# A change to a kernel

A Trainium2 kernel in Tile. Each change is traced through the code before it is run; then its result is given, and at the end why.

## The inputs

From the reference program:

~~~python
D_MODEL = 1024
BATCH = 1
SEQ = 1024
DEPTH = 1
SSM_WIDTH = D_MODEL // 2
SSM_GROUP = 16
SSM_GROUPS = SSM_WIDTH // SSM_GROUP
SSM_STATE = 64
N_HEADS = 8
HEAD_DIM = 64
ATTN_WIDTH = N_HEADS * HEAD_DIM
KV_DIM = HEAD_DIM
IDX_HEADS = 4
IDX_DIM = 64
INDEX_TOPK = 256
Q_BLOCK = 128
N_BRANCH = 2
D_FF = -(-8 * D_MODEL // (3 * 256)) * 256
RMS_EPS = 1e-6
DT_MIN = 1e-3
DT_MAX = 1e-1
IN_SIZES = (SSM_WIDTH, ATTN_WIDTH, KV_DIM, KV_DIM, IDX_HEADS * IDX_DIM, IDX_DIM, IDX_HEADS, N_BRANCH * D_MODEL)
IN_COLS = sum(IN_SIZES)
IN_SPLITS = tuple(int(s) for s in np.cumsum(IN_SIZES)[:-1])
DEPTH_2 = 2
SSD_HEAD_DIM = 64
SSD_WIDTH = D_MODEL
SSD_HEADS = SSD_WIDTH // SSD_HEAD_DIM
SSD_GROUPS = 4
SSD_STATE = 128
SSD_CONV = 4
SSD_CHUNK = 128
SSD_CONV_CH = SSD_WIDTH + 2 * SSD_GROUPS * SSD_STATE
DA_QK_DIM = 64
DA_V_DIM = 128
DA_HEADS = D_MODEL // DA_V_DIM
DA_QK_WIDTH = DA_HEADS * 2 * DA_QK_DIM
DA_WIDTH = DA_HEADS * DA_V_DIM
REL_BUCKETS = 32
REL_MAX_DIST = 128
def setup_inputs(seed=0):
    out = dict(first_inputs(seed))
    for name, value in second_inputs(seed + 1).items():
        if name != "x":
            out[name + "_2"] = value
    return out
def setup_inputs(seed=0):
    import zlib
    import numpy as np
    out = dict(_drawn_inputs(seed))
    spreads = {}
    factors = {'norm1_g': 3.127,
     'A_re': 8.0,
     'B_re': 3.105,
     'B_im': 3.172,
     'C_re': 3.15,
     'C_im': 3.205,
     'b_glu': 8.0,
     'q_norm_g': 8.0,
     'k_norm_g': 8.0,
     'idx_k_norm_g': 6.019}
    for name, (base, spread) in spreads.items():
        noise = np.random.default_rng([zlib.crc32(name.encode()), seed]).standard_normal(out[name].shape)
        drawn = base * np.exp(spread * noise) if base else spread * noise
        out[name] = __import__('jax').numpy.asarray(drawn.astype(out[name].dtype))
    for name, factor in factors.items():
        out[name] = (out[name] * factor).astype(out[name].dtype)
    return out
~~~

## The kernel

This version passes the check below. Parts that the changes do not touch are left out, as marked.

~~~python
import math
from contextlib import ExitStack
from itertools import chain
import concourse.bass as bass
import concourse.tile as tile
from concourse import mybir
F32 = mybir.dt.float32
F32R = mybir.dt.float32r
I32 = mybir.dt.int32
I16 = mybir.dt.int16
U16 = mybir.dt.uint16
BF16 = mybir.dt.bfloat16
# ... lines 13 to 15 left out
PSUM = bass.MemoryType.PSUM
DRAM = bass.MemoryType.DRAM
P = 128
T = 1024
D = 1024
NT = T // P
H2 = 512
EPS = 1e-6
NEG = -1.0e30
# ... lines 25 to 31 stand in the diff
FIRST = 0.63
AIM = 249
OUT = -2.0 ** 101
# ... lines 35 to 42 stand in the diff
    def __init__(self, nc, pool):
        self.nc, self.pool = nc, pool
        self.units, self.keys = [], {}
        self.wide, self.wide_pool, self.pair = {}, None, None
        self.raw, self.parts = {}, {}
        self.pos = 0
        self.limit = 1 << 30
    def add(self, key, w, r0, nk, c0, m):
        self.keys[key] = len(self.units)
        self.units.append((key, w, r0, nk, c0, m))
# ... lines 53 to 56 left out
        t = self.pool.tile([P, 8, P], F32, name="wraw", tag="wraw", bufs=2)
# ... lines 58 to 60 left out
    def split(self, i):
# ... lines 62 to 64 left out
        if key in self.wide and self.wide_pool is None:
# ... lines 66 to 68 left out
        if key in self.wide:
# ... lines 70 to 73 left out
            self.nc.scalar.activation(hi, t, AF.Copy)
# ... lines 75 to 77 left out
        hi = self.pool.tile([P, 8, P], F32R, name="whi", tag="whi", bufs=2)
        lo = self.pool.tile([P, 8, P], F32R, name="wlo", tag="wlo", bufs=2)
        self.nc.scalar.activation(hi[:, :nk, :m], t[:, :nk, :m], AF.Copy)
# ... lines 81 to 108 left out
class Seven:
# ... lines 110 to 124 left out
        self.slot = -1
# ... lines 126 to 128 left out
    def load(self):
        while len(self.raws) < len(self.groups):
# ... lines 131 to 134 left out
            if self.second(g) and self.raw_pool is None:
# ... lines 136 to 141 left out
                    t = self.wp.tile([P, 8, P], F32, name="wraw", tag="wraw", bufs=2)
                self.nc.sync.dma_start(t, w[:, c0 + i * P:c0 + (i + 1) * P].rearrange("(k p) m -> p k m", p=P))
                ts += [t[:, 0:4], t[:, 4:8]]
            self.raws.append(ts)
# ... lines 146 to 157 left out
    def split(self, v, p):
        if isinstance(p, tuple) and p[2]:
            self.w.append(self.kept.pop((v, p[:2])))
# ... lines 161 to 170 left out
        if p == 4:
            self.nc.scalar.activation(hi, a[3], AF.Copy, scale=-1.0)
# ... lines 173 to 176 left out
        self.w.append((hi, lo))
# ... lines 178 to 195 left out
        for _ in range(n):
# ... lines 197 to 218 left out
HALF = (slice(0, H2), slice(H2, T))
def drive(spine, *sides):
    live = [[g, r, 0.0] for g, r in sides]
    for _ in spine:
        for s in live:
            if s[0] is None:
                continue
            s[2] += 1.0
            while s[0] is not None and s[2] >= s[1]:
                s[2] -= s[1]
                if next(s[0], StopIteration) is StopIteration:
                    s[0] = None
    for s in live:
        if s[0] is not None:
            for _ in s[0]:
                pass
def part(g, n):
    for _ in range(n):
        if next(g, StopIteration) is StopIteration:
            return
        yield
# ... lines 240 to 246 stand in the diff
class Body:
    def __init__(self, tc, ctx, ins, out, general=False):
        self.tc, self.nc, self.ctx, self.I = tc, tc.nc, ctx, ins
        self.out, self.general = out[0], general
        self.cp = ctx.enter_context(tc.tile_pool(name="const", bufs=1))
        self.wp = ctx.enter_context(tc.tile_pool(name="w", bufs=1))
        self.pd = ctx.enter_context(tc.tile_pool(name="pd", bufs=3, space=PSUM))
        self.px = ctx.enter_context(tc.tile_pool(name="px", bufs=2, space=PSUM))
        self.po = ctx.enter_context(tc.tile_pool(name="po", bufs=1, space=PSUM))
        self.dram = ctx.enter_context(tc.tile_pool(name="dram", bufs=1, space=DRAM))
        self.ws = Weights(self.nc, self.wp)
        self.later = []
    def psd(self):
        return self.pd.tile([P, H2], F32, name="psd", tag="d")
    def psx(self):
        return self.px.tile([P, T], F32, name="psx", tag="x")
    def pso(self):
        return self.po.tile([P, 4, P], F32, name="po", tag="o")
    def mm(self, *a, **k):
        self.nc.tensor.matmul(*a, **k)
    def tr(self, out, in_, part=0):
        n = in_.shape[0]
        self.nc.tensor.transpose(out, in_, self.ident[part:part + n, part:part + n])
    def rsqrt(self, pool, out, ss, n, tag, eps=None):
# ... lines 271 to 274 left out
        if eps is None:
# ... lines 276 to 280 left out
        for _ in range(3):
# ... lines 282 to 286 left out
    def consts(self):
        nc, cp, I = self.nc, self.cp, self.I
        self.load_x(0)
        self.tables("natural_log_exp_and_others")
        self.ident = cp.tile([P, P], F32, name="ident")
        nc.gpsimd.memset(self.ident, 0.0)
        nc.gpsimd.affine_select(self.ident, self.ident, pattern=[[-1, P]], compare_op=ALU.not_equal,
# ... lines 294 to 307 left out
        tiles = [rows, rows2, rows3]
        self.col = {}
        def put(tile_, r, name, src, n):
# ... lines 311 to 315 left out
        put(rows3, 0, "norm1", v(I["norm1_g"][0]), 8)
        self.cols = [cp.tile([P, t.shape[0]], F32, name=f"cols{i}") for i, t in enumerate(tiles)]
        ps = self.psx()
        self.tr(ps[:, :8], rows3)
# ... lines 320 to 323 left out
        r = put(rows, 0, "norm2", v(I["norm2_g"][0]), 8)
        r = put(rows, r, "nw0", v(I["norm_w_2"][0]), 8)
        r = put(rows, r, "nw1", v(I["norm_w_2"][1]), 8)
        r = put(rows, r, "final", v(I["final_norm_w_2"]), 8)
        r = put(rows, r, "ssdn", v(I["ssd_norm_w_2"][0]), 8)
        r = put(rows, r, "conv_b", v(I["conv_b_2"][0]), 16)
        r = put(rows, r, "D", v(I["D_skip"][0]), 4)
        r = put(rows, r, "b_glu", v(I["b_glu"][0]), 4)
        r = put(rows, r, "hgn", v(I["hgrn_norm_w_2"][0]), 1)
        r = put(rows, r, "subln", v(I["subln_w_2"][0]), 1)
        for name, src in (("qn", "q_norm_g"), ("kn", "k_norm_g"), ("kin", "idx_k_norm_g")):
# ... lines 335 to 338 left out
        r = put(rows, r, "lb0", v(I["hgrn_lower_bounds_2"][0]), 16)
        nrow = put(rows, r, "lb1", v(I["hgrn_lower_bounds_2"][1]), 16)
        r = 0
        for k in range(4):
            r = put(rows2, r, f"cw{k}", v(I["conv_w_2"][0, k]), 16)
        r = put(rows2, r, "A_re", I["A_re"][0].rearrange("(a b) n -> a (b n)", b=2), 16)
        nrow2 = put(rows2, r, "A_im", I["A_im"][0].rearrange("(a b) n -> a (b n)", b=2), 16)
        def turn():
            for _ in range(CONSTS):
                yield
            ps = self.psx()
            self.tr(ps[:, :nrow], rows[:nrow])
            self.tr(ps[:, 512:512 + nrow2], rows2[:nrow2])
            nc.vector.tensor_copy(self.cols[0][:, :nrow], ps[:, :nrow])
            nc.vector.tensor_copy(self.cols[1][:, :nrow2], ps[:, 512:512 + nrow2])
        self.later.append(turn())
# ... lines 355 to 357 left out
    def go_on(self):
        self.later = [g for g in self.later if next(g, StopIteration) is not StopIteration]
    def dense_half(self, key, parts, h, xhi, xlo, evac):
        s = h if isinstance(h, slice) else HALF[h]
        ps = self.psd()[:, :s.stop - s.start]
        for pi, ((whi, wlo, nk, m), k0) in enumerate(parts):
            for k in range(nk):
                hi, lo = xhi[:, k0 + k, s], xlo[:, k0 + k, s]
                last = pi == len(parts) - 1 and k == nk - 1
                self.mm(ps[:m], whi[:, k, :m], hi, start=(pi == 0 and k == 0), stop=False)
                self.mm(ps[:m], whi[:, k, :m], lo, start=False, stop=False)
                self.mm(ps[:m], wlo[:, k, :m], hi, start=False, stop=last)
                if k % 4 == 3:
                    self.go_on()
                    if not last:
# ... lines 373 to 380 left out
    def dense_turned(self, keys, xhi, xlo, evac):
        for key in keys:
            whi, wlo, nk, _ = self.ws.get(key)
        for t in range(0, NT, 2):
            ps = self.psd()
            for i in range(2):
                s = slice((t + i) * P, (t + i + 1) * P)
# ... lines 388 to 404 left out
    def split2(self, hi, lo, src, scale=None):
        nc = self.nc
        if scale is None:
            nc.scalar.activation(hi, src, AF.Copy)
            nc.vector.tensor_sub(lo, src, hi.bitcast(F32))
        else:
            nc.scalar.activation(hi, src, AF.Copy, scale=scale)
            nc.vector.scalar_tensor_tensor(lo, src, scale, hi.bitcast(F32), op0=ALU.mult, op1=ALU.subtract)
    def load_split(self, hi, lo, src, scale=None):
        raw = lo.bitcast(F32)
        self.nc.scalar.dma_start(raw, src)
        self.split2(hi, lo, raw, scale)
class Block1(Body):
    def pool(self, name, side=None, **k):
        kw = {"name": name, "bufs": 1, "reuse_waits": "tile"}
        if side is not None:
            kw["side"] = side
        kw.update(k)
        return self.tc.tile_pool(**kw)
    def load_x(self, h):
        for i in range(4 * h, 4 * h + 4):
            t = self.xin.tile([P, D], F32, name="xt", tag="xt", bufs=NT)
            self.nc.sync.dma_start(t, self.I["x"][0][i * P:(i + 1) * P, :])
            self.xt.append(t)
    def norm_in(self, h, hhi, hlo):
        nc, xp = self.nc, self.xin
        xt = self.xt[4 * h:4 * h + 4]
        for i0 in range(0, 4, 2):
            ss = xp.tile([P, 2], F32, name="ss", tag="ss", bufs=4)
            rs = xp.tile([P, 2], F32, name="rs", tag="rs", bufs=4)
            for i in range(2):
                sq = xp.tile([P, D], BF16, name="sq", tag="sq", bufs=1)
                nc.scalar.activation(sq, xt[i0 + i], AF.Square, accum_out=ss[:, i:i + 1])
            self.rsqrt(xp, rs, ss, D, f"n{i0}")
            for i in range(2):
                x, r = xt[i0 + i], rs[:, i:i + 1]
                if SCALE[h][i0 + i] == "A":
                    nc.scalar.activation(x, x, AF.Copy, scale=r)
                else:
                    (nc.gpsimd if SCALE[h][i0 + i] == "P" else nc.vector).tensor_scalar(x, x, r, None, op0=ALU.mult)
        yield
        for k in range(0, 8, 2):
            ps = self.psx()
            for e in range(2):
                for i in range(4):
                    self.tr(ps[:, e * H2 + i * P:e * H2 + (i + 1) * P], xt[i][:, (k + e) * P:(k + e + 1) * P])
                self.split2(hhi[:, k + e, HALF[h]], hlo[:, k + e, HALF[h]], ps[:, HALF[e]], self.c("norm1", k + e))
            yield
    def k_norm(self, pool, kf, g, put, wait, v=None, vt=None, a=0):
        nc = self.nc
        r = slice(a, a + 64)
        sq = pool.tile([P, H2], F32, name="hsq", tag="hsq", bufs=1)[r]
# ... lines 457 to 462 stand in the diff
            nc.vector.tensor_copy(vt, px[:, :256])
        yield
        px = self.pso().rearrange("p a b -> p (a b)")
        for i in range(4):
            self.mm(px[:, i:i + 1], sq[:, i * P:(i + 1) * P], self.ones[r, 0:1], start=True, stop=True)
        rs = pool.tile([P, 4], F32, name="krs", tag="krs", bufs=2)
        self.rsqrt(pool, rs, px[:, 0:4], 64, "kr")
        for _ in range(wait):
            yield
        px = self.pso().rearrange("p a b -> p (a b)")
        for i in range(4):
            self.mm(px[r, i * P:(i + 1) * P], rs[:, i:i + 1].to_broadcast([P, 64]), self.ident, start=True, stop=True)
        nc.vector.scalar_tensor_tensor(kf, kf, g[r], px[r], op0=ALU.mult, op1=ALU.mult)
        put(kf)
    def stack(self, dst, src, a):
        nc = self.nc
        nc.scalar.activation(dst[a:a + 64], src, AF.Copy)
        nc.vector.tensor_sub(dst[64 - a:128 - a], src, dst[a:a + 64].bitcast(F32))
    def stack_swapped(self, dst, src, a, first):
        nc = self.nc
        nc.scalar.activation(dst[64 - a:128 - a], src, AF.Copy)
# ... lines 484 to 495 left out
    def s5_params(self, cp):
        nc, I = self.nc, self.I
        with self.pool("s5p", "left") as tp:
# ... lines 499 to 548 left out
            nc.vector.reciprocal(den, den)
# ... lines 550 to 561 left out
        nc.vector.tensor_reduce(self.mask16, self.ident.rearrange("p (a b) -> p b a", b=16), axis=AX.X, op=ALU.add)
    def s5_setup(self, pool, half):
        nc, I = self.nc, self.I
        G, g0 = 8, half * 8
        gs = slice(g0, g0 + G)
# ... lines 567 to 580 left out
        ps = self.psx()
        for o in range(2):
            for q in range(2):
                self.tr(ps[:, (o * 2 + q) * P:(o * 2 + q + 1) * P], craw[:, o, q])
        pv = ps[:, :512].rearrange("n (o a b p) -> n o a b p", o=2, a=G, b=2)
        for b in range(2):
            r = slice(b * 64, b * 64 + 64)
# ... lines 588 to 591 left out
        cfb = [self.cf[:, o, gs][:, :, None].to_broadcast([P, G, 16]) for o in range(2)]
# ... lines 593 to 595 left out
        for b in range(2):
            r = slice(b * 64, b * 64 + 64)
# ... lines 598 to 600 left out
        def pwb(o):
            return self.pw[:, o, gs][:, :, :, None].to_broadcast(sh)
        def ccb(o):
            return cc[:, o][:, :, None, :].to_broadcast(sh)
# ... lines 605 to 610 left out
        for _ in range(S5W[0]):
            yield
        psk = self.psx()
# ... lines 614 to 630 left out
        def prb(o):
            return self.pwr[:, o, gs][:, :, :, None].to_broadcast(sh)
        def btb(o):
            return bt[:, o][:, :, None, :].to_broadcast(sh)
# ... lines 635 to 640 left out
        for _ in range(S5W[1]):
            yield
        self.bpt = bpt = pool.tile([P, 2, G, P], F32, name="bpt", tag="C")
        for ri in range(2):
            ps = self.psx()
            for g in range(G):
                self.tr(ps[:, g * P:(g + 1) * P], bp[:, ri, g].rearrange("n j p -> n (j p)"))
            nc.scalar.activation(bpt[:, ri].rearrange("q g n -> q (g n)"), ps, AF.Copy)
            yield
    def s5_run(self, pool, half, ud, ys):
        nc = self.nc
        G, gs = 8, slice(half * 8, half * 8 + 8)
        U = pool.tile([P, 16, P], F32, name="U", tag="B0")
        for f in range(2):
            ut = pool.tile([P, T], F32, name="uT", tag="A")
            nc.sync.dma_start(ut, ud[half * 2 + f])
            ps = self.psx()
            for j in range(8):
                self.tr(ps[:, j * P:(j + 1) * P], ut[:, j::8])
            tm = pool.tile([P, 8, 8, 16], F32, name="tm", tag="ut")
            nc.scalar.activation(tm.rearrange("c g j p -> c j g p"),
                                 ps.rearrange("c (j g p) -> c j g p", j=8, g=8), AF.Copy)
            yield
            ps = self.psx()
            for g in range(8):
                self.tr(ps[:, g * P:(g + 1) * P], tm[:, g].rearrange("c j p -> c (j p)"))
            nc.scalar.activation(U[:, f * 8:(f + 1) * 8].rearrange("q g c -> q (g c)"), ps, AF.Copy)
# ... lines 668 to 670 left out
        for q in range(2):
            ps = self.psx()
            for g in range(4 * q, 4 * q + 4):
                for ri in range(2):
                    for b in range(2):
                        r = slice(b * 64, b * 64 + 64)
                        c0 = (ri * 4 + g % 4) * P
                        self.mm(ps[r, c0:c0 + P], self.bpt[:, ri, g, r], U[:, 2 * g + b], start=True, stop=True)
            nc.scalar.activation(S[:, :, 4 * q:4 * q + 4, 1:129],
                                 ps.rearrange("n (r g c) -> n r g c", r=2, g=4), AF.Copy)
# ... lines 681 to 688 left out
        def axpy(outr, outi, inr, ini, k, shape):
            wr = self.bw[:, 0, gs, k][:, :, None].to_broadcast(shape)
            wi = self.bw[:, 1, gs, k][:, :, None].to_broadcast(shape)
# ... lines 692 to 695 left out
            v.tensor_mul(t[0], inr, wr)
            g.tensor_tensor(t[2], inr, wi, op=ALU.mult)
            v.tensor_mul(t[1], ini, wi)
            g.tensor_tensor(t[3], ini, wr, op=ALU.mult)
            v.tensor_add(outr, outr, t[0])
            g.tensor_tensor(outi, outi, t[2], op=ALU.add)
            v.tensor_sub(outr, outr, t[1])
# ... lines 703 to 719 stand in the diff
            ps = self.psx()
            yb = pool.tile([P, 8, P], F32, name="yb", tag="ut")
            for b in range(2):
                r = slice(b * 64, b * 64 + 64)
                for gl in range(4):
                    g = f * 4 + gl
                    o = ps[:, b * H2 + gl * P:b * H2 + (gl + 1) * P]
# ... lines 727 to 734 left out
            ps = self.psx()
            for j in range(8):
                self.tr(ps[:, j * P:(j + 1) * P], yb[:, j])
            ys(half * 2 + f, ps.rearrange("f (j c) -> f j c", j=8))
            yield
    def idx_scores(self, pool, isc, off, qis, kis, wit, sums=None):
        nc = self.nc
        for i in range(2, NT):
            S = (i + 1) * P
            dst = isc[:, off[i]:off[i] + S]
            for hd in range(4):
                ps = self.psx()
# ... lines 747 to 756 left out
                elif hd == 3 and sums is not None:
                    nc.vector.scalar_tensor_tensor(dst, rl[:, :S], w, dst, op0=ALU.mult, op1=ALU.add,
                                                   accum_out=sums[:, 0, i - 2:i - 1])
                    sq = pool.tile([P, T], BF16, name="isq", tag="isq", bufs=1)
                    nc.scalar.activation(sq[:, :S], dst, AF.Square, accum_out=sums[:, 1, i - 2:i - 1])
# ... lines 762 to 767 left out
    def select_near(self, pool, isc, off, mb, moff, sums, tab):
        nc, v = self.nc, self.nc.vector
        nq = NT - 2
# ... lines 771 to 787 left out
        v.tensor_mul(step, pw, dev[:, None, :].to_broadcast([P, ROUNDS, nq]))
# ... lines 789 to 819 left out
        v.tensor_tensor(w8, w8, cnt[:, :, None].to_broadcast([P, nq, 8]), op=ALU.is_equal)
# ... lines 821 to 827 left out
        for q in range(nq):
# ... lines 829 to 835 left out
            last = 0.0
            for n0, c0 in enumerate(range(0, S, H2)):
# ... lines 838 to 840 left out
                v.tensor_tensor_scan(rk[:, :n], e, e, last, op0=ALU.add, op1=ALU.max)
                v.scalar_tensor_tensor(e, rk[:, :n], d[:, q:q + 1], e, op0=ALU.is_le, op1=ALU.mult,
                                       accum_out=ties[:, n0, q:q + 1])
                last = rk[:, n - 1:n]
            v.tensor_tensor(gt, gt, eq, op=ALU.add)
            nc.scalar.activation(dst, gt, AF.Identity, scale=-NEG, bias=neg[:, 0:1])
# ... lines 847 to 851 left out
    def select(self, pool, isc, off, mb, moff):
        nc, v = self.nc, self.nc.vector
        nq, nd = NT - 2, SEL_DVE
# ... lines 855 to 868 left out
        for q in range(nq):
            s = slice(off[q + 2], off[q + 2] + (q + 3) * P)
            keys.append(hk[:, s])
            half.append(isc[:, s].bitcast(U16).rearrange("p (n h) -> p n h", h=2))
# ... lines 873 to 905 left out
        for q in range(nq):
            lo, up = temp(q, "rk"), temp(q, "eq")
            nc.scalar.activation(lo, half[q][:, :, 0], AF.Identity, scale=sg[:, 0, q:q + 1], bias=sg[:, 1, q:q + 1])
# ... lines 909 to 919 left out
        for q in range(nq):
# ... lines 921 to 928 left out
            last = 0.0
            for c0 in range(0, S, H2):
# ... lines 931 to 933 left out
                v.tensor_tensor_scan(rk[:, :n], e, e, last, op0=ALU.add, op1=ALU.max)
                v.scalar_tensor_tensor(e, rk[:, :n], cnt[:, q:q + 1], e, op0=ALU.is_le, op1=ALU.mult)
                last = rk[:, n - 1:n]
            v.tensor_tensor(gt, gt, eq, op=ALU.add)
            nc.scalar.activation(dst, gt, AF.Identity, scale=-NEG, bias=neg[:, 0:1])
            yield
    def attend(self, pool, qd, kst, vt, qrs, mb, moff, yatd):
        nc = self.nc
        def scores(hp, i):
            S = (i + 1) * P
            p = pool.tile([P, 2, T], F32, name="p", tag="p", bufs=2)
            sm = pool.tile([P, 8], F32, name="sm", tag="sm", bufs=4)
            for e in range(2):
                ps = self.psx()
                for v in range(2):
                    for c0 in range(0, S, H2):
                        n = max(256, min(H2, S - c0))
                        self.mm(ps[:, c0:c0 + n], qst[:, e, i * P:(i + 1) * P], kst[:, v, c0:c0 + n],
                                start=(v == 0), stop=(v == 1), skip_group_check=True)
# ... lines 953 to 965 stand in the diff
                n = min(4, i + 1 - t0)
                ps = self.psx()
                for t in range(n):
                    for e in range(2):
                        self.tr(ps[:, (t * 2 + e) * P:(t * 2 + e + 1) * P], p[:, e, (t0 + t) * P:(t0 + t + 1) * P])
                pt = pool.tile([P, 4, 2, P], F32, name="pt", tag="pt", bufs=2)
                dst = pt[:, :n].rearrange("s t e q -> s (t e q)")
                if t0 == 0:
                    nc.scalar.activation(dst, ps[:, :n * 256], AF.Copy)
                else:
# ... lines 976 to 996 stand in the diff
            nc.sync.dma_start(qf, qd[hp])
# ... lines 998 to 1004 stand in the diff
                yield
# ... lines 1006 to 1019 stand in the diff
        w_in = I["w_in"][0]
        order = [("ki", 1408, 68), ("qi0", 1152, 128), ("qi1", 1280, 128)]
        order += [(f"u{m}", m * P, P) for m in range(4)]
        order += [("kv", 1024, 128)]
        order += [(f"q{m}", 512 + m * P, P) for m in range(4)]
        gates = [(f"gs{m}", 1476 + m * P, P) for m in range(8)] + [(f"ga{m}", 2500 + m * P, P) for m in range(8)]
        for key, c0, m in order + gates[:GATES]:
# ... lines 1027 to 1052 left out
        self.prjq = self.esq.enter_context(self.pool("prjq", "left"))
        self.xin = self.esn.enter_context(self.pool("xin", "left"))
        self.xt = []
    def block1(self):
        nc, I, ws = self.nc, self.I, self.ws
# ... lines 1058 to 1060 left out
        for _ in part(norm, 3):
# ... lines 1062 to 1066 left out
        yatd = self.dram.tile([4, P, T], F32, name="yatd")
        outer, pp, esq, qp = self.outer, self.prj, self.esq, self.prjq
        kst = outer.tile([P, 2, T], F32R, name="kst")
        vt = outer.tile([P, NT, 64], F32, name="vt")
        qrs = outer.tile([P, 2, NT, 8], F32, name="qrs")
        wit = outer.tile([P, NT, 4], F32, name="wit")
        moff = [P * i * (i + 1) // 2 for i in range(NT + 1)]
        mb = outer.tile([P, moff[NT]], BF16, name="mb")
# ... lines 1075 to 1079 left out
        off = [0, 0] + [moff[i] - moff[2] for i in range(2, NT)]
# ... lines 1081 to 1084 left out
        qss = qp.tile([P, NT, 8], F32, name="qss")
        def ev_idx(key, h, ps):
            s = slice(h * H2, h * H2 + H2)
            if key == "ki":
                kf = qp.tile([P, H2], F32, name="kif", tag="qn", bufs=2)
                nc.scalar.activation(kf[0:68], ps[0:68], AF.Copy)
                def put(kn):
                    self.stack(kis[:, 0, s], kn, 0)
                    self.stack_swapped(kis[:, 1, s], kn, 0, kis[:, 0, s])
                def rest():
                    pw = self.pso().rearrange("p a b -> p (a b)")
                    for i in range(4):
                        self.tr(pw[:, i * 4:(i + 1) * 4], kf[64:68, i * P:(i + 1) * P], 64)
                    nc.vector.tensor_scalar(wit[:, 4 * h:4 * h + 4].rearrange("p a b -> p (a b)"), pw[:, :16], 0.0625,
                                            None, op0=ALU.mult)
                    yield from self.k_norm(qp, kf[0:64], self.c("kin"), put, WAIT[0])
                self.later.append(rest())
# ... lines 1102 to 1105 left out
        drive(self.dense_pair(["ki", "qi0"], hhi, hlo, ev_idx), (norm, TUNE[0]))
        self.esn.close()
        gqk = qp.tile([P, 1], F32, name="gqk")
        nc.vector.tensor_mul(gqk, self.c("qn"), self.c("kn"))
        kk = qp.tile([P, H2], F32, name="kk")
        self.s5_params(self.s5c)
        esi = ExitStack()
        isc = esi.enter_context(self.pool("isc", "left")).tile([P, moff[NT] - moff[2]], F32, name="isc")
        for _ in self.dense(["qi1"], hhi, hlo, ev_idx):
            pass
        sums = tab = None
        if not self.general:
            sums = qp.tile([P, 2, NT - 2], F32, name="sums")
            tab = qp.tile([P, I["search"].shape[1]], F32, name="tab")
            nc.sync.dma_start(tab, I["search"])
        scores = self.idx_scores(xp, isc, off, qis, kis, wit, sums)
        def ev_prj(key, h, ps):
            s = slice(h * H2, h * H2 + H2)
            if key[0] == "u":
                u = pp.tile([P, H2], F32, name="u", tag="ga", bufs=2)
                nc.scalar.activation(u, ps, AF.Copy)
                nc.sync.dma_start(ud[int(key[1:])][:, s], u)
            elif key == "kv":
# ... lines 1129 to 1135 stand in the diff
                    self.stack_swapped(kst[:, 1 - h, s], kn, a, kst[:, h, s])
                self.later.append(self.k_norm(qp, kf, gqk, put, WAIT[1], vf[64:128],
                                              vt[:, 4 * h:4 * h + 4].rearrange("p a b -> p (a b)"), a))
            elif key[0] == "q":
                m = int(key[1:])
                qn = qp.tile([P, H2], F32, name="qn", tag="qn", bufs=2)
                nc.scalar.activation(qn, ps, AF.Copy)
                nc.sync.dma_start(qd[m][:, s], qn)
                sq = qp.tile([P, H2], F32, name="hsq", tag="hsq", bufs=1)
                nc.scalar.activation(sq, ps, AF.Square)
                def rest():
                    yield
                    yield
                    px = self.pso().rearrange("p a b -> p (a b)")
                    for i in range(4):
                        self.mm(px[:, 2 * i:2 * i + 2], sq[:, i * P:(i + 1) * P], self.blk[:, 0:P:64], start=True, stop=True)
                    nc.vector.tensor_copy(qss[:, 4 * h:4 * h + 4, 2 * m:2 * m + 2], px[:, :8].rearrange("p (i e) -> p i e", i=4))
                    if key == "q3" and h == 1:
                        self.rsqrt(qp, qrs[:, 0].rearrange("p i e -> p (i e)"), qss.rearrange("p i e -> p (i e)"), 64, "qr")
                        nc.vector.tensor_scalar(qrs[:, 1], qrs[:, 0], -0.125, None, op0=ALU.mult)
                        nc.vector.tensor_scalar(qrs[:, 0], qrs[:, 0], 0.125, None, op0=ALU.mult)
                self.later.append(rest())
        for _ in scores:
# ... lines 1159 to 1162 left out
        if self.general:
# ... lines 1164 to 1172 left out
        def ev_rest(key, h, ps):
            if key[0] != "g":
                return ev_prj(key, h, ps)
            s = slice(h * H2, h * H2 + H2)
# ... lines 1177 to 1179 left out
            nc.scalar.activation(g, ps, AF.Tanh, scale=0.5)
# ... lines 1181 to 1191 left out
        drive(self.dense([f"u{m}" for m in range(4)] + rest, hhi, hlo, ev_rest), (sel, TUNE[1]), (part(s5, S5N), TUNE[2]))
        while self.later:
# ... lines 1194 to 1199 left out
        att = self.attend(ap, qd, kst, vt, qrs, mb, moff, yatd)
# ... lines 1201 to 1212 left out
        for _ in part(spine, TUNE[11]):
            pass
        drive(spine, (weave(att, s5_end(), TUNE[8]), TUNE[3]))
# ... lines 1216 to 1223 left out
        def ev_glu(key, h, ps):
            m = int(key[3:])
            s = slice(h * H2, h * H2 + H2)
            sg = pp.tile([P, H2], F32, name="sg", tag="ga", bufs=2)
            nc.scalar.activation(sg, ps, AF.Tanh, scale=0.5, bias=hbg[:, m:m + 1])
# ... lines 1229 to 1232 left out
        for _ in self.dense([f"glu{m}" for m in range(4)], yhi, ylo, ev_glu):
# ... lines 1234 to 1238 left out
        def fill():
            for f in range(4):
                for s in HALF:
                    self.load_split(yahi[:, f, s], yalo[:, f, s], yatd[f][:, s])
# ... lines 1243 to 1245 left out
        def ev_mrg(key, h, ps):
            m = int(key[2:])
            s = slice(h * H2, h * H2 + H2)
# ... lines 1249 to 1276 left out
        with self.pool("xld", "right") as xl:
            def ev_wo(key, h, ps):
                m = int(key[2:])
                s = HALF[h]
                xc = xl.tile([P, 4, P], F32, name="xc", tag="xc", bufs=3)
                nc.scalar.dma_start(xc, I["x"][0][h * H2:(h + 1) * H2, m * P:(m + 1) * P].rearrange("(i p) d -> p i d", p=P))
                def rest():
                    yield
                    pt = self.psx()
                    for i in range(4):
                        self.tr(pt[:, i * P:(i + 1) * P], xc[:, i])
                    t = xh[m] = rp.tile([P, H2], F32, name=f"xh{m}", tag=f"xh{m}")
                    nc.scalar.activation(t, pt[:, :H2], AF.Copy)
# ... lines 1290 to 1292 left out
                self.later.append(rest())
            for h in range(2):
                for _ in self.dense([f"wo{m}" for m in range(8)], mhi, mlo, ev_wo, (h,), ("", "'")[h]):
                    pass
                if h == 0:
                    self.later.append(self.norm_first(rp, xh, "norm2", x))
                else:
                    sev.feed(8)
            while self.later:
# ... lines 1302 to 1306 left out
        def new(name, bufs=1):
            return fp.tile([P, H2], F32, name=name, tag=name, bufs=bufs)
        wait = []
        def store(g, i, j):
            wait.append((hd[g // 2 * 2 + i][:, HALF[j]], sil.pop((g // 2, i, j))))
        def stores():
            while wait:
                nc.sync.dma_start(*wait.pop(0))
        def ev_up(g, p, bank):
            b = st.setdefault(g, {})
            v, gate, pair = nc.vector, g % 2 == 0, g // 2
            if isinstance(p, tuple):
                r, k, j = p
                if k == 0 and bank is None:
                    b[r, j] = self.psd()
                elif k == 1 and bank is not None:
# ... lines 1323 to 1331 left out
            if bank is None:
# ... lines 1333 to 1346 left out
            if p == 1:
                b["p1"] = new("p1", 2)
                nc.scalar.activation(b["p1"], bank, AF.Copy)
# ... lines 1350 to 1360 left out
            elif p == 5:
                stores()
                b["p5"] = new("p5")
                nc.scalar.activation(b["p5"], bank, AF.Copy)
# ... lines 1365 to 1394 left out
        with self.pool("ffd", "right") as fp:
# ... lines 1396 to 1399 left out
            def fill(n, a):
                p0, p1 = parts[n]
                for s in HALF:
# ... lines 1403 to 1407 left out
            def ev_dn(key, h, ps):
                p0, m = (int(x) for x in key[2:].split("_"))
                s = HALF[h]
# ... lines 1411 to 1440 left out
    def norm_scale(self, pool, h):
        ps = self.pso().rearrange("p a b -> p (a b)")
# ... lines 1443 to 1447 left out
        pb = self.psx()
# ... lines 1449 to 1504 left out
    def square_acc(self, pool, acc, x, m, s):
# ... lines 1506 to 1508 left out
        else:
            sq = pool.tile([P, H2], F32, name="sq", tag="sq", bufs=1)[:, :s.stop - s.start]
# ... lines 1511 to 1527 left out
class Block2(Block1):
    def even_setup(self):
        nc, I, cp, ws = self.nc, self.I, self.cp, self.ws
# ... lines 1531 to 1550 left out
    def ssd(self, uhi, ulo):
        nc, I = self.nc, self.I
# ... lines 1553 to 1573 left out
        live = {}
# ... lines 1575 to 1649 left out
            at = tp.tile([P, P], F32, name="at")
            v.tensor_copy(at, ps[:, 0:P])
            nc.sync.dma_start(acd, at)
        def group(g):
# ... lines 1654 to 1709 left out
            def values(c, sc, ce, st):
                cs = slice(c * P, c * P + P)
                po = self.pso()
                for t in range(2):
                    for e in range(2):
                        h = 2 * t + e
                        o = po[e * 64:e * 64 + 64, t]
                        self.mm(o, X[:, c, h], sc[:, h], start=True, stop=(c == 0))
                        if c:
                            self.mm(o, st[:, h], ce[:, h], start=False, stop=True)
                y = sp.tile([P, 2, P], F32, name="y", tag="y", bufs=2)
                for t in range(2):
                    v.scalar_tensor_tensor(y[:, t], xs[t][:, cs], dcol[:, 2 * g + t:2 * g + t + 1], po[:, t],
                                           op0=ALU.mult, op1=ALU.add)
                    nc.gpsimd.tensor_tensor(y[:, t], y[:, t], sz[t][:, cs], op=ALU.mult)
                q2 = sp.tile([P, 2, P], F32, name="q2", tag="q2", bufs=2)
                nc.scalar.activation(q2, y, AF.Square)
                if g == 0:
                    v.tensor_add(acc[:, cs], q2[:, 0], q2[:, 1])
                else:
                    v.tensor_add(acc[:, cs], acc[:, cs], q2[:, 0])
                    v.tensor_add(acc[:, cs], acc[:, cs], q2[:, 1])
                nc.sync.dma_start(yad[2 * g:2 * g + 2, :, cs].rearrange("t p l -> p t l"), y)
            st = last = None
            for c in range(8):
# ... lines 1735 to 1739 left out
                last, st = (c, sc, ce, st), sn
# ... lines 1741 to 1755 left out
        def end():
            yield from side
            es.close()
            px = self.pso().rearrange("p a b -> p (a b)")
# ... lines 1760 to 1770 left out
    def bias_rows(self, tp):
        nc, v, rb = self.nc, self.nc.vector, self.I["rel_bias_2"]
# ... lines 1773 to 1797 left out
        nc, I = self.nc, self.I
# ... lines 1799 to 1814 left out
    def diff_head(self, pool, h, live, ybd):
        nc = self.nc
        v = nc.vector
        qs, ks, vt, sg = live.pop(f"q{h}"), live.pop(f"k{h}"), live.pop(f"v{h}"), live.pop(f"g{h}")
# ... lines 1819 to 1821 left out
        sm = pool.tile([P, 6, 8], F32, name="dsm", tag="dsm", bufs=2)
# ... lines 1823 to 1835 left out
        def softmax(i, p):
            S = (i + 1) * P
            v.tensor_scalar(sm[:, 0:2, i:i + 1], sm[:, 0:2, i:i + 1], -0.125, None, op0=ALU.mult)
            for c in range(2):
                nc.scalar.activation(p[:, c, :S], p[:, c, :S], AF.Exp, bias=sm[:, c, i:i + 1], scale=0.125,
                                     accum_out=sm[:, 2 + c, i:i + 1])
            r = sm[:, 4, i:i + 1]
            v.reciprocal(r, sm[:, 3, i:i + 1])
            v.scalar_tensor_tensor(r, r, self.lam, sm[:, 2, i:i + 1], op0=ALU.mult, op1=ALU.mult)
            v.scalar_tensor_tensor(p[:, 0, :S], p[:, 1, :S], r, p[:, 0, :S], op0=ALU.mult, op1=ALU.add)
        def turn(i, p):
            S = (i + 1) * P
            ps = self.psx()
            for t in range(i + 1):
                self.tr(ps[:, t * P:(t + 1) * P], p[:, 0, t * P:(t + 1) * P])
            pt = pool.tile([P, 8, P], F32, name="pt", tag="pt", bufs=2)
            n0 = (i + 2) // 2 * P
            ptf = pt.rearrange("p t q -> p (t q)")
            nc.scalar.activation(ptf[:, :n0], ps[:, :n0], AF.Copy)
            if S > n0:
                v.tensor_copy(ptf[:, n0:S], ps[:, n0:S])
            return pt
        def values(i, pt):
            po = self.pso()
            for t in range(i + 1):
                self.mm(po[:, 0], pt[:, t], vt[:, t], start=(t == 0), stop=(t == i))
            sq = pool.tile([P, P], F32, name="osq", tag="osq", bufs=2)
            nc.scalar.activation(sq, po[:, 0], AF.Square, accum_out=sm[:, 5, i:i + 1])
            v.tensor_copy(oo[:, i], po[:, 0])
        ps, pts = {}, {}
# ... lines 1866 to 1889 left out
        ps = self.psx()
# ... lines 1891 to 1893 left out
        v.scalar_tensor_tensor(yb, ps, self.subw, sg, op0=ALU.mult, op1=ALU.mult)
        nc.sync.dma_start(ybd[h], yb)
        yield
    def even(self):
# ... lines 1898 to 1921 left out
        live = {}
        def ev(key, h, ps):
# ... lines 1924 to 1938 left out
            elif n == "v":
                if h == 0:
                    live[nm] = pool.tile([P, 8, P], F32, name="vt", tag="vt")
                vf = pool.tile([P, H2], F32, name="vf", tag="vf", bufs=1)
                nc.scalar.activation(vf, ps, AF.Copy)
                vt = live[nm]
                def rest():
                    px = self.psx()
# ... lines 1947 to 1994 left out
        def last():
# ... lines 1996 to 2016 left out
        for _ in self.dense([f"eo1_{m}" for m in range(8)], b1[0], b1[1], ev_o1):
# ... lines 2018 to 2032 left out
class Block3(Block2):
# ... lines 2034 to 2063 left out
    def hgrn_head(self, pool, h, live, yod):
        nc, v = self.nc, self.nc.vector
        kt, qt, vt, sg, gam = (live.pop(f"{n}{h}") for n in ("kt", "qt", "vt", "sg", "gam"))
        am = self.am[h % 2]
        ps = self.psx()
# ... lines 2069 to 2073 left out
        ps = self.psx()
# ... lines 2075 to 2083 left out
        ps = self.psx()
# ... lines 2085 to 2098 left out
        for q in range(2):
            po = self.pso()
# ... lines 2101 to 2106 left out
            sq = pool.tile([P, 4, P], F32, name="osq", tag="osq")
# ... lines 2108 to 2115 left out
        ps = self.psx()
# ... lines 2117 to 2122 left out
    def odd(self):
# ... lines 2124 to 2131 left out
        hp = es.enter_context(self.pool("hgrn", "right"))
# ... lines 2133 to 2145 left out
        live = {}
# ... lines 2147 to 2202 left out
        def spine(h):
            if h % 2 == 0:
                vt = hp.tile([P, 8, 2, P], F32, name="vt", tag="vt", bufs=2)
# ... lines 2206 to 2212 left out
                def ev_vf(key, hf, ps):
                    vf = hv.tile([P, H2], F32, name="vf", tag="vf", bufs=2)
                    nc.scalar.activation(vf, ps, AF.Copy)
                    px = self.psx()
# ... lines 2217 to 2238 left out
        def last():
# ... lines 2240 to 2253 left out
        ps = self.psx()
# ... lines 2255 to 2267 left out
    def exact_heads(self):
# ... lines 2269 to 2273 left out
        with self.pool("exact", "right") as xp:
# ... lines 2275 to 2280 left out
            vt = xp.tile([P, P], F32, name="vt")
            e = xp.tile([P, P], F32, name="e")
            x = xp.tile([P, P], F32, name="x")
            with tc.For_i(0, 16, 1) as h:
# ... lines 2285 to 2288 left out
                with tc.For_i(0, 8, 1) as c:
                    nc.sync.dma_start(un, self.xod[:, :, bass.ds(c * P, P)].rearrange("k p t -> p k t"))
                    px = self.psx()
                    for kk in range(8):
                        sq = xp.tile([P, P], F32, name="sqx", tag="sqx", bufs=2)
# ... lines 2294 to 2299 left out
                    for n in (1, 0, 2, 3):
# ... lines 2301 to 2303 left out
                        if n == 2:
                            v.tensor_copy(vv, ps)
                            px = self.psx()
# ... lines 2307 to 2322 left out
                    po = self.pso()
# ... lines 2324 to 2332 left out
                    px = self.psx()
# ... lines 2334 to 2380 left out
        for _ in load(a[0], a[1], range(8), 2):
# ... lines 2382 to 2386 left out
        for _ in load(a[0], a[1], range(12, 16)):
# ... lines 2388 to 2412 left out
    def final_rows(self, pool, tiles):
        nc, n = self.nc, len(tiles)
        rs = None
        for j, i in enumerate(tiles):
# ... lines 2417 to 2419 left out
            if rs is None:
                px = self.pso().rearrange("p a b -> p (a b)")
# ... lines 2422 to 2470 left out
def kernel(**inputs):
# ... lines 2472 to 2477 left out
    for name in _INS + list(tables):
        a = tables[name]() if name in tables else _np.ascontiguousarray(inputs[name])
        arrays[f"in_{name}_dram"] = a
        args.append(nc.dram_tensor(f"in_{name}_dram", a.shape, mybir.dt.from_np(a.dtype), kind="ExternalInput").ap())
    args.append(nc.dram_tensor("out_0_dram", (1, T, D), F32, kind="ExternalOutput").ap())
# ... lines 2483 to 2486 left out
~~~

## The check

Each version is built for the chip and then run in the instruction-level simulator with its race detector on. The run must end, and the outputs must be finite and agree with the reference within bounds. A version can fail by a data race, a semaphore race, a deadlock, NaN or inf, wrong values, a read of memory that it has not written, or a refusal by the build. The simulator fills memory that was never written with NaN and refuses most reads of bytes that still belong to an earlier tile. Tile gives a tile its slot at its first write; tiles of one tag take their slots in the order in which the code first writes them, while other ready work may be reordered; a deadlock over slots is found when the kernel is built.

## Change 1, to the kernel above

~~~diff
--- before.py
+++ after.py
@@ -25,7 +25,7 @@
 TOPK = 256
 PI = math.pi
 LIM = 76.0
-TUNE = [0.4, 0.4, 3, 0, 0.65, 0.55, 1, 1.0, 2, 0.5, 0.5, 4]
+TUNE = [0.4, 0.4, 3, 0, 0.65, 0.55, 1, 1.0, 1.4, 0.5, 0.5, 4]
 SEL_DVE = 4
 SEL_ACT = (0, 4, 5)
 ROUNDS = 14
@@ -35,8 +35,7 @@
 GATES = 6
 SCALE = ("AVAV", "VVAV")
 CONSTS = 4
-WAIT = [2, 12]
-YAT = 1
+WAIT = [2, 8]
 S5N = 19
 S5W = [6, 4, 1]
 class Weights:
@@ -240,7 +239,7 @@
 def weave(main, side, n):
     for i, _ in enumerate(main):
         yield
-        if i % n == n - 1:
+        if int((i + 1) / n) > int(i / n):
             next(side, None)
             yield
     yield from side
@@ -457,6 +456,8 @@
         nc.gpsimd.tensor_tensor(sq, kf, kf, op=ALU.mult)
         yield
         if vt is not None:
+            for _ in range(4):
+                yield
             px = self.pso().rearrange("p a b -> p (a b)")
             for i in range(4):
                 self.tr(px[:, i * 64:(i + 1) * 64], v[:, i * P:(i + 1) * P], 64)
@@ -703,17 +704,15 @@
             g.tensor_tensor(outi, outi, t[3], op=ALU.add)
         for i in range(1, 8):
             axpy(Sb[:, 0, :, :, i], Sb[:, 1, :, :, i], Sb[:, 0, :, :, i - 1], Sb[:, 1, :, :, i - 1], 0, [P, G, 16])
-            if i % 2:
-                yield
+            yield
         E = Sb[:, :, :, :, 7]
         for lev, k in ((1, 7), (2, 8), (4, 9), (8, 10)):
             n = 16 - lev
             axpy(E[:, 0, :, lev:], E[:, 1, :, lev:], E[:, 0, :, :n], E[:, 1, :, :n], k, [P, G, n])
-        yield
+            yield
         for i in range(7):
             axpy(Sb[:, 0, :, 1:, i], Sb[:, 1, :, 1:, i], E[:, 0, :, :15], E[:, 1, :, :15], i, [P, G, 15])
-            if i % 2:
-                yield
+            yield
         for _ in range(S5W[2]):
             yield
         for f in range(2):
@@ -953,13 +952,13 @@
                 nc.vector.tensor_tensor_reduce(p[:, e, :S], ps[:, :S], mb[:, moff[i]:moff[i] + S], 1.0, -3.0e38,
                                                op0=ALU.add, op1=ALU.max, accum_out=sm[:, e:e + 1])
             return p, sm
-        def softmax(hp, i, p, sm):
+        def softmax(hp, i, p, sm, rec):
             S = (i + 1) * P
             nc.vector.tensor_mul(sm[:, 2:4], sm[:, 0:2], qrs[:, 1, i, 2 * hp:2 * hp + 2])
             for e in range(2):
                 nc.scalar.activation(p[:, e, :S], p[:, e, :S], AF.Exp, bias=sm[:, 2 + e:3 + e],
                                      scale=qrs[:, 0, i, 2 * hp + e:2 * hp + e + 1], accum_out=sm[:, 4 + e:5 + e])
-            nc.vector.reciprocal(sm[:, 6:8], sm[:, 4:6])
+            nc.vector.reciprocal(rec[:, i], sm[:, 4:6])
         def turn(i, p):
             pts = []
             for t0 in range(0, i + 1, 4):
@@ -976,21 +975,22 @@
                     nc.vector.tensor_copy(dst, ps[:, :n * 256])
                 pts.append((t0, n, pt))
             return pts
-        def values(hp, i, pts, sm, yat):
+        def values(hp, i, pts, rec, yat):
             po = self.pso()
-            rb = pool.tile([P, P], F32, name="rb", tag="rb", bufs=2)
-            for e in range(2):
-                self.mm(po[e * 64:e * 64 + 64, 1], sm[:, 6 + e:7 + e].to_broadcast([P, 64]), self.ident,
-                        start=True, stop=True)
-            nc.scalar.activation(rb, po[:, 1], AF.Copy)
             for t0, n, pt in pts:
                 for t in range(n):
                     for e in range(2):
                         self.mm(po[e * 64:e * 64 + 64, 0], vt[:, t0 + t], pt[:, t, e],
                                 start=(t0 + t == 0), stop=(t0 + t == i), skip_group_check=True)
-            nc.vector.tensor_mul(yat[:, i * P:(i + 1) * P], po[:, 0], rb)
-            if i == NT - 1:
-                nc.sync.dma_start(yatd[hp], yat)
+            nc.scalar.activation(yat[i // 4][:, i % 4 * P:(i % 4 + 1) * P], po[:, 0], AF.Copy)
+        def scale(hp, i, pts, rec, yat):
+            ps, h = self.psx(), i // 4
+            for j in range(4):
+                for e in range(2):
+                    self.mm(ps[e * 64:e * 64 + 64, j * P:(j + 1) * P], rec[:, 4 * h + j, e:e + 1].to_broadcast([P, 64]),
+                            self.ident, start=True, stop=True)
+            nc.vector.tensor_mul(yat[h], yat[h], ps[:, :H2])
+            nc.sync.dma_start(yatd[hp][:, HALF[h]], yat[h])
         turned = last = None
         for hp in range(4):
             qf = pool.tile([P, T], F32, name="qf", tag="qf", bufs=1)
@@ -998,7 +998,8 @@
             qst = pool.tile([P, 2, T], F32R, name="qst", tag="qst", bufs=1)
             for e in range(2):
                 self.stack(qst[:, e], qf[e * 64:e * 64 + 64], e * 64)
-            yat = pool.tile([P, T], F32, name="yat", tag="yat", bufs=YAT)
+            yat = [pool.tile([P, H2], F32, name="yat", tag="yat", bufs=2) for _ in range(2)]
+            rec = pool.tile([P, NT, 2], F32, name="rec", tag="rec", bufs=2)
             yield
             for i in range(NT):
                 p, sm = scores(hp, i)
@@ -1006,14 +1007,19 @@
                 if turned is not None:
                     values(*turned)
                     yield
+                    if turned[1] % 4 == 3:
+                        scale(*turned)
+                        yield
                 if last is not None:
                     turned = *last[:2], turn(last[1], last[2]), *last[3:]
                     yield
-                softmax(hp, i, p, sm)
-                last = hp, i, p, sm, yat
+                softmax(hp, i, p, sm, rec)
+                last = hp, i, p, rec, yat
         values(*turned)
         yield
-        values(*last[:2], turn(last[1], last[2]), *last[3:])
+        turned = *last[:2], turn(last[1], last[2]), *last[3:]
+        values(*turned)
+        scale(*turned)
         yield
     def block1_units(self):
         I, ws = self.I, self.ws
@@ -1129,7 +1135,7 @@
                 a = 64 * h
                 kf = kk[a:a + 64]
                 nc.scalar.activation(kf, ps[0:64], AF.Copy)
-                vf = qp.tile([P, H2], F32, name="kvf", tag="qn", bufs=2)
+                vf = qp.tile([P, H2], F32, name="kvf", tag="qn" if self.general else "kvf", bufs=2)
                 nc.scalar.activation(vf[64:128], ps[64:128], AF.Copy)
                 def put(kn):
                     self.stack(kst[:, h, s], kn, a)
~~~

### Trace

1. Hunks in order.
 - `TUNE[8]` goes from 2 to 1.4, the weave ratio.
 - `WAIT` goes from [2, 12] to [2, 8], and `YAT` goes away.
 - `weave` gets a fractional test.
 - `k_norm` gets four yields before the `vt` transposes. This touches tags "hsq" (bufs=1), "o" (PSUM, bufs=1) and the `v` tile.
 - `s5_run` gets more yields.
 - `softmax` writes `rec[:, i]`.
 - `values` loses `rb` and its two matmuls, and copies `po[:, 0]` into a half of `yat`.
 - `scale` is new. It uses one "x" tile, multiplies by it and stores half a row block.
 - `yat` becomes two [P, 512] tiles, tag bufs=2. `rec` is [P, 8, 2], bufs=2.
 - The tail of `attend` calls `scale`.
 - `kvf` gets its own tag outside general mode.

2. `weave` with n=1.4. i=0: int(0.71)=0, no step. i=1: int(1.43)=1 against 0, a step. i=2: int(2.14)=2 against 1, a step. i=3: int(2.86)=2, none. The side advances five times in seven, and `yield from side` finishes it. Nothing is lost, and int() never jumps by more than one because 1/1.4 < 1.

3. `attend`, operands. `rec[:, 4*h+j, e:e+1].to_broadcast([P, 64])` is an SBUF stationary operand and `self.ident` the moving one. The output is `ps[e*64:e*64+64, j*P:(j+1)*P]`, so out[m, q] = rec[q], the factor the removed `rb` held. Each matmul is a closed group, and the columns 0 to 511 fill one bank. `tensor_mul(yat[h], yat[h], ps[:, :H2])` has one PSUM input, which VectorE allows.

4. `attend`, order. At `turned[1]` = 3, `scale` has h=0 and reads rec columns 0 to 3, all written by earlier `softmax` calls. At 7, h=1 reads columns 4 to 7. That call falls in the next hp at i=1, but `turned` carries the old `rec` and `yat`. Is a `yat` slot taken too early? For hp=1, `yat[0]` is first written by values(1, 0), traced at i=2, after scale(0, 7) at i=1. At the end `values(*turned)` is index 6, then index 7 is turned, valued and scaled. Both halves of all four hp are stored, and `fill` loads halves of `yatd`. This part closes.

5. `s5_run` yields. They change the pace of the generator and not the order within it. The lines that start the rest are left out, so nothing is concluded from them.

6. `kvf`. Two tiles, for h=0 and h=1, with bufs=2 under their own tag outside general mode. The delayed transposes therefore do not hold a "qn" slot. That deals with the `v` tile, but `sq` is also held across the new yields.

7. Cadence of `go_on`. In `dense_half`, `if k % 4 == 3: self.go_on()` with nk=8 gives two calls for each half. The evacuation comes after the second, going by the loop's shape (its end is left out). Unit order is "kv", then "q0" to "q3". Let call 1 be the first after the evacuation of kv h=0. Then kv h=1 is evacuated after call 2, q0 h=0 after 4, q0 h=1 after 6.

8. Old `k_norm` times. h=0: `sq` written at 1, transposes at 2, the `sq` matmuls at 3. h=1 is appended after call 2: `sq` at 3, later in the list than h=0's matmuls; transposes at 4, matmuls at 5. q0 h=0 writes its "hsq" after 4. Its write waits for the matmuls of call 5, which need nothing from q0, so it resolves.

9. New times.
 - K0 (kv h=0): `sq` at 1, yields through 5, transposes at 6, matmuls at 7.
 - K1 (kv h=1): `sq` at 3, yields at 4, 5, 6 and 7, transposes at 8, matmuls at 9.
 - Q (q0 h=0): `sq` after 4; its `rest` yields at 5 and 6, and its matmuls come at 7.

 `self.later` is run in append order, so at call 7 K0 comes before Q.

10. Tag "hsq", one slot, order of first writes: K0 (1), K1 (3), Q (after 4). Is K1's early write alone fatal? No: K0's matmuls at 7 depend only on K0's `sq` and on the "o" tiles before them, so they can be scheduled while K1 waits. K1 then gets the slot.

11. Q's `sq` needs K1's tile released. Its last readers are K1's matmuls `self.mm(px[:, i:i + 1], sq[...], self.ones[r, 0:1], ...)` at call 9. Those write a new `pso()` tile. Tag "o" also has bufs=1, and its first writes in code order are: K0 transposes (6), K0 matmuls (7), Q matmuls (7), K1 transposes (8), K1 matmuls (9).

12. Q's matmuls are the first write of the third of these, and they read Q's `sq`. So:
 - Q `sq` waits for the "hsq" slot, held until K1's matmuls are done;
 - K1's matmuls wait for their turn on "o", behind Q's matmuls;
 - Q's matmuls wait for Q's `sq`.

 This is a closed cycle. Reordering other ready work cannot open it, since first writes of one tag keep the code's order.

13. Does the shorter `WAIT[1]` help? It counts only after the `sq` matmuls: K0's last step stays at 3+12 = 7+8 = 15. It does not move calls 7 or 9. Would a different evacuation point matter? One call later everywhere shifts K1 and Q alike: K1's `sq` matmuls still come seven calls after its append and Q's three after its own, with appends two apart, so Q's are still two calls ahead.

14. Remaining doubt: the definition of `rest` and the body of `dense` are left out, so that q0 directly follows kv rests on the `order` list in `block1_units`.

15. Forecast. The `attend` rewrite traces clean. The four yields in `k_norm` put Q's use of the single "o" slot ahead of K1's, while Q's "hsq" write stands behind K1's read. That slot cycle does not depend on timing and should be met when the kernel is built, as a deadlock.

Verdict before the run: it deadlocks (chance of passing: 12 in 100).

### Result

The version deadlocked.

~~~text
DeadlockException: Deadlock detected!
Tile whi_2038 (needed by I-2040, InstActivation from kernel.py::79) is waiting for a slot of tag 'whi' (without tag= or offset=, a tile's tag is its name) of pool 'w' (bufs=2); all of that tag's slots are held by whi_1816, whi_1890.
Tile hsq_1852 (needed by I-1853, InstActivation from kernel.py::1151) is waiting for a slot of tag 'hsq' (without tag= or offset=, a tile's tag is its name) of pool 'prjq' (bufs=1); all of that tag's slots are held by hsq_1835.
Tile wraw_2042 (needed by I-2043, InstDMACopy from kernel.py::58) is waiting for a slot of tag 'wraw' (without tag= or offset=, a tile's tag is its name) of pool 'w' (bufs=2); all of that tag's slots are held by wraw_1820, wraw_1894.
Tile psd_1958 (needed by I-1959, InstMatmult from kernel.py::265) is waiting for a slot of tag 'd' of pool 'pd' (bufs=3); all of that tag's slots are held by psd_1822, psd_1854, psd_1896.
Tile mt_2872 (needed by I-2873, InstDMACopy from kernel.py::686) is waiting for a slot of tag 'C' of pool 's5_0' (bufs=1); all of that tag's slots are held by bpt_2350.
If the tiles on a line above must be live at the same time, raise bufs= for their tag or give some of them another tag.
  line 2489, in kernel: with tile.TileContext(nc) as tc:
~~~

## Trying a fix

Steps 8 to 12 found this fault. `hsq_1852`, written at line 1151, is Q's square; its holder `hsq_1835` is K1's. The matmuls that would free K1's square stand behind Q's on "o". The first writes of "hsq" must follow the order of those matmuls.

~~~diff
--- before.py
+++ after.py
@@ -453,9 +453,12 @@
         nc = self.nc
         r = slice(a, a + 64)
+        if vt is not None:
+            for _ in range(2):
+                yield
         sq = pool.tile([P, H2], F32, name="hsq", tag="hsq", bufs=1)[r]
         nc.gpsimd.tensor_tensor(sq, kf, kf, op=ALU.mult)
         yield
         if vt is not None:
-            for _ in range(4):
+            for _ in range(2):
                 yield
             px = self.pso().rearrange("p a b -> p (a b)")
~~~

Two of the four yields now precede the square. The "hsq" writes become K0 at 3, Q after 4, K1 at 5, q0 h=1 after 6; their matmuls come at 7, 7, 9, 9 in that same order. Transposes stay at 6 and 8, and `ki` is unchanged. No space is added. The "whi", "wraw" and "d" waits fit as consequences; the "C" wait keeps some risk of a second fault. Chance of passing: 85 in 100.

The patched version passed the check.

The run passes, so this deadlock is gone. The patched version was not run on a chip. The patch cures the fault: both tags now take their first writes in agreeing order. It keeps all four yields. It gives up the early square, and q0's Square must wait for K0's matmuls at call 7. The order still rests on fixed yield counts. General mode, where `kvf` shares "qn", is not shown as tested, and no hunk was tested alone.

## Why change 1 failed

The rule is that tiles of one tag are first written in code order, stated with the check. For two single-slot tags, the order in which tiles take "hsq" must therefore agree with the order in which their readers take "o". Before the change the squares at 1, 3 and 4 had their matmuls at 3, 5 and 7, so the two orders agreed.

On a chip. The build stops while the instructions are being ordered, so no program exists and nothing reaches a chip.

The trace in hindsight. The forecast was right, and by the real cause. Steps 9 to 12 decided it, and their calls hold when recounted. Steps 7 and 14 rested on the left-out `dense` and end of `dense_half`; the ids from psd_1822 to I-1853 bear them out, since they place K1's square halfway through q0 h=0 and q0's evacuation after its second half. The `attend` and `weave` edits that steps 2 to 4 cleared stand unchanged in the patched version.

To carry over. When yields are added to a generator that holds a single-slot tile across them, list the first writes of every single-slot tag it shares with its neighbours, and check that no neighbour's tile comes earlier in one tag's order while needing the slot this generator still holds in another. A tag with more slots can close the same cycle once all of its slots are held.
